# A change to a kernel

A Trainium2 kernel in Tile for eight cores. Each change is traced through the code before it is run; then its result is given, and at the end why.

## The inputs

From the reference program:

~~~python
D_MODEL = 1024
BATCH = 1
SEQ = 1024
DEPTH = 1
DILATED_PATTERNS = ((128, 1), (512, 4), (2048, 16))
N_GROUPS = len(DILATED_PATTERNS)
HEADS_PER_GROUP = 4
N_HEADS_A = N_GROUPS * HEADS_PER_GROUP
HEAD_DIM = 128
QKV_WIDTH = N_HEADS_A * HEAD_DIM
ATTN_OUT = HEADS_PER_GROUP * HEAD_DIM
CONV_DIM = D_MODEL
CONV_WIDTH = 31
D_FF = 2816
FFN_CONV_WIDTH = 3
N_BUCKETS = 32
MAX_DISTANCE = 2048
IN_WIDTH = 3 * QKV_WIDTH + 2 * CONV_DIM + 2 * D_MODEL
RMS_EPS = 1e-6
LN_EPS = 1e-5
NEG_INF = -1e30
kernel_name = "hybrid_dilated_attn_conformer_convffn"
_drawn_inputs = setup_float32
def setup_float32(seed: int = 0) -> dict:
    key = jax.random.key(0)
    ks = jax.random.split(key, 24)
    f32 = jnp.float32
    nrm = lambda k, shape, scale: jax.random.normal(k, shape, f32) * scale
    gain = lambda k, shape: 1.0 + 0.05 * jax.random.normal(k, shape, f32)
    return {
        "x": jax.random.normal(ks[0], (BATCH, SEQ, D_MODEL), f32),
        "w_in": nrm(ks[1], (DEPTH, D_MODEL, IN_WIDTH), D_MODEL ** -0.5),
        "b_gate": nrm(ks[2], (DEPTH, 2 * D_MODEL), 0.02),
        "rel_bias": nrm(ks[3], (N_BUCKETS, N_HEADS_A), 0.5),
        "w_attn_out": nrm(ks[4], (DEPTH, ATTN_OUT, D_MODEL), ATTN_OUT ** -0.5),
        "conv_dw_w": nrm(ks[5], (DEPTH, CONV_WIDTH, CONV_DIM), CONV_WIDTH ** -0.5),
        "conv_dw_b": nrm(ks[6], (DEPTH, CONV_DIM), 0.02),
        "conv_ln_g": gain(ks[7], (DEPTH, CONV_DIM)),
        "conv_ln_b": nrm(ks[8], (DEPTH, CONV_DIM), 0.02),
        "conv_pw_w": nrm(ks[9], (DEPTH, CONV_DIM, D_MODEL), CONV_DIM ** -0.5),
        "w_out": nrm(ks[10], (DEPTH, D_MODEL, D_MODEL), D_MODEL ** -0.5),
        "norm_mix_pre": gain(ks[11], (DEPTH, D_MODEL)),
        "norm_mix_post": gain(ks[12], (DEPTH, D_MODEL)),
        "norm_ffn_pre": gain(ks[13], (DEPTH, D_MODEL)),
        "norm_ffn_post": gain(ks[14], (DEPTH, D_MODEL)),
        "w_up": nrm(ks[15], (DEPTH, D_MODEL, 2 * D_FF), D_MODEL ** -0.5),
        "ffn_conv_w": nrm(ks[16], (DEPTH, FFN_CONV_WIDTH, 2 * D_FF), FFN_CONV_WIDTH ** -0.5),
        "ffn_conv_b": nrm(ks[17], (DEPTH, 2 * D_FF), 0.02),
        "w_down": nrm(ks[18], (DEPTH, D_FF, D_MODEL), D_FF ** -0.5),
    }
def setup_float32(seed=0):
    import zlib
    import numpy as np
    out = dict(_drawn_inputs(seed))
    spreads = {}
    factors = {'b_gate': 8.0, 'conv_ln_b': 3.492, 'ffn_conv_b': 3.476}
    for name, (base, spread) in spreads.items():
        noise = np.random.default_rng([zlib.crc32(name.encode()), seed]).standard_normal(out[name].shape)
        drawn = base * np.exp(spread * noise) if base else spread * noise
        out[name] = __import__('jax').numpy.asarray(drawn.astype(out[name].dtype))
    for name, factor in factors.items():
        out[name] = (out[name] * factor).astype(out[name].dtype)
    return out
def setup_inputs():
    return {k: jnp.asarray(v).astype(jnp.bfloat16) for k, v in setup_float32(0).items()}
~~~

## The kernel

This version passes the check below.

~~~python
from contextlib import ExitStack
import math
import numpy as np
import ml_dtypes
import concourse.bass as bass
import concourse.tile as tile
import concourse.replica_groups as rgs
from concourse import mybir
BF = mybir.dt.bfloat16
F32 = mybir.dt.float32
ACT = mybir.ActivationFunctionType
ALU = mybir.AluOpType
AX = mybir.AxisListType
GROUPS = [list(range(8))]
P = 128
K8 = 8
TK = 130
ARMS = 512
NPE = 13
NDV = 13
NPO = 5
NE = 5
TAGS = {
    "wglu": "xs_b", "crecv": "an", "ohs": "w_ao", "bc": "w_pw0", "tg": "sendC", "xo_h": "cs", "xo_tok": "t1", "g_post": "cs",
    "x1": "recv_c", "mixed": "hoT", "x1t": "sq", "fin": "tz", "h2": "zc", "h2n": "hoT", "nmu2": "rv", "var": "rv",
    "wd0": "w_g0", "wd1": "w_g1", "wd2": "w_g2", "wd3": "w_g3", "wd4": "w_pw0", "wd5": "w_pw1",
    "fu": "th", "accP": "th", "every0": "w_ao", "every1": "w_o0", "ft": "accD", "dg": "pT1", "R": "pe1", "hN": "xs_a", "jk0": "pe0", "jk1": "pe1",
    "wu0": "wu0", "wu1": "hT", "wu2": "xs_b", "wu3": "wk", "wu4": "wv", "wu5": "xs_a", "wu6": "wq", "wu7": "diag",
    "wu8": "wu0", "wu9": "hT", "wu10": "xs_b",
    "ac0": "qT", "ac1": "kT", "ac2": "kv0", "ad0": "vt", "ad1": "pT0", "ad2": "pT1", "ge0": "B", "ge1": "cn", "ge2": "sendC",
}
BUFS = {"sq": 2, "rv": 2}
XN = ("pe0", "pe1", "pT0", "pT1")
XW = 640
def input_shard_spec():
    return {}
def _bucket(d):
    me = 16
    df = np.maximum(d, 1).astype(np.float32)
    large = me + (np.log(df / np.float32(me)) / np.float32(math.log(2048 / me)) * np.float32(16)).astype(np.int32)
    large = np.minimum(large, 31)
    return np.where(d < me, d, large)
def _onehot():
    tab = np.zeros((33, 5 * XW), np.float32)
    for t in range(5):
        for y in range(XW):
            dl = 511 - y
            if t == 0:
                d, r = 2 * dl, 1
            elif t == 1:
                d, r = 2 * dl - 1, 1
            elif t == 2:
                d, r = 2 * dl + 1, 1
            elif t == 3:
                d, r = 2 * dl, 4
            else:
                d, r = 2 * dl, 16
            ok = d >= 0 and d % r == 0 and d // r <= 128
            tab[int(_bucket(np.array([d]))[0]) if ok else 32, t * XW + y] = 1.0
    return tab.astype(ml_dtypes.bfloat16)
def kernel(tc, ins, outs):
    nc = tc.nc
    V, S, T, G, Q = nc.vector, nc.scalar, nc.tensor, nc.gpsimd, nc.sync
    st = ExitStack()
    pid = nc.partition_id()
    par = pid % 2
    oth = (pid + 1) % 2
    slot = pid // 2
    x = ins["x"]
    w_in = ins["w_in"][0]
    out = outs[0][0]
    ident_c = nc.inline_tensor(np.eye(128).astype(ml_dtypes.bfloat16), name="ident_c")
    rev_c = nc.inline_tensor(np.eye(128)[::-1].astype(ml_dtypes.bfloat16), name="rev_c")
    oh_c = nc.inline_tensor(_onehot(), name="oh_c")
    hm = np.ones((8, 128), np.float32)
    hm[0] = 0.0
    hm_c = nc.inline_tensor(hm, name="hm_c")
    dram = st.enter_context(tc.tile_pool(name="dr", bufs=1, space=bass.MemoryType.DRAM))
    sb = st.enter_context(tc.tile_pool(name="sb", bufs=1))
    def mk(shape, dt, name, tag=None, bufs=1):
        return sb.tile(list(shape), dt, name=name, tag=TAGS.get(name, tag or name), bufs=BUFS.get(TAGS[name], 1) if name in TAGS else bufs)
    hT = mk([P, K8, 512], BF, name="hT")
    wq3 = [mk([P, K8, 3, P], BF, name="w" + c) for c in "qkv"]
    diag = mk([P, NPE, P], BF, name="diag")
    cn = mk([P, 30 + 1024], BF, name="cn")
    B = mk([P, 1408], BF, name="B")
    ident = mk([P, P], BF, name="ident")
    rev = mk([P, P], BF, name="rev")
    vecA = mk([P, 8], F32, name="vecA")
    vecB = mk([P, 32], F32, name="vecB")
    ones = mk([P, P], BF, name="ones")
    vecT = mk([P, 232], F32, name="vecT")
    xoT = mk([P, K8, TK], BF, name="xoT")
    hoT = mk([P, K8, TK], BF, name="hoT")
    recv_c = mk([P, K8, TK], BF, name="recv_c")
    recv_a = mk([P, K8, 65], BF, name="recv_a")
    hmask = mk([P, 1], F32, name="hmask")
    V.memset(ones[:], 1.0 / 1024)
    I32 = mybir.dt.int32
    MAGIC = float(0x5F3759DF)
    HS = math.sqrt(0.375)
    def rsqrt(out, v, n, name):
        y = mk([P, n], F32, name="qy" + name, tag="qy" + str(n), bufs=2)
        a = mk([P, n], F32, name="qa" + name, tag="qa" + str(n), bufs=2)
        V.tensor_scalar(out=y[:].bitcast(I32), in0=v.bitcast(I32), scalar1=-0.5, scalar2=MAGIC, op0=ALU.mult, op1=ALU.add)
        V.scalar_tensor_tensor(out=a[:], in0=y[:], scalar=HS, in1=y[:], op0=ALU.mult, op1=ALU.mult)
        V.tensor_tensor(out=a[:], in0=a[:], in1=v, op=ALU.mult)
        V.scalar_tensor_tensor(out=a[:], in0=a[:], scalar=-HS * 10.0 / 3.0, in1=a[:], op0=ALU.add, op1=ALU.mult)
        V.scalar_tensor_tensor(out=out, in0=a[:], scalar=1.875, in1=y[:], op0=ALU.add, op1=ALU.mult)
    st.enter_context(tc.manual_schedule(engines={mybir.EngineType.PE, mybir.EngineType.Activation, mybir.EngineType.DVE, mybir.EngineType.SP}))
    def rows(ap):
        return ap.rearrange("(r c) -> r c", c=P)
    xr = x[0].rearrange("(l two) d -> two l d", two=2)
    xs = mk([P, 4, 1024], BF, name="xs_a")
    wglu = mk([P, K8, 2, 2 * P], BF, name="wglu")
    wv = w_in[:, 0:4608].rearrange("(k p) (s j c) -> j p k s c", p=P, s=9, j=4)
    wg = w_in[:, 4608:6656].rearrange("(k p) (s j c) -> j p k s c", p=P, s=2, j=4)
    vec0 = mk([8, P], BF, name="vec0")
    vec1 = mk([32, P], BF, name="vec1")
    vec2 = mk([128, P], BF, name="vec2")
    vec3 = mk([96, P], BF, name="vec3")
    rbj = mk([33, 3], BF, name="rbj")
    xo_tok = mk([P, 1024], BF, name="xo_tok")
    xo_h = mk([2, 1024], BF, name="xo_h")
    ohs = mk([33, 4 * XW], BF, name="ohs")
    bc = mk([1, 4 * XW], BF, name="bc")
    big = []
    def ld(out, in_, depth=4):
        n = int(np.prod(out.shape[1:]))
        if n >= 2048:
            h = out.shape[1] // 2
            ld(out[:, 0:h, :], in_[:, 0:h, :], depth)
            ld(out[:, h:2 * h, :], in_[:, h:2 * h, :], depth)
            return
        d = Q.dma_start(out=out, in_=in_)
        if len(big) >= depth:
            tc.add_manual_dep(d.ins, big[-depth].ins.name, mybir.DependencyInfo(mybir.DependencyClass.Sync, mybir.DependencyReason.DATA), reason="bound the load backlog")
        big.append(d)
    S.dma_start(out=ident[:], in_=ident_c[:])
    S.dma_start(out=vec0[:], in_=rows(ins["norm_mix_pre"][0]))
    for n in range(4):
        ld(out=xs[:, n, :], in_=xr[bass.ds(par, 1), n * P:(n + 1) * P, :].rearrange("o l d -> (o l) d"))
    for h in range(4):
        for s in (1, 0):
            ld(out=wglu[:, 2 * h:2 * h + 2, s, :], in_=wg[bass.ds(slot, 1), :, 2 * h:2 * h + 2, s, :].rearrange("o p k c -> (o p) k c"), depth=5)
    glu_last = big[-1]
    for s in (6, 7, 8, 3, 0, 4, 1, 5, 2):
        ld(out=wq3[s // 3][:, :, s % 3, :], in_=wv[bass.ds(slot, 1), :, :, s, :].rearrange("o p k c -> (o p) k c"))
    V.memset(rbj[:], -1e30)
    G.dma_start(out=rbj[0:32, :], in_=ins["rel_bias"].rearrange("b (g j) -> j b g", j=4)[bass.ds(slot, 1), :, :].rearrange("o b g -> (o b) g"), allow_slow_non_contiguous=True)
    gl = G.dma_start(out=rev[:], in_=rev_c[:])
    tc.add_manual_dep(gl.ins, glu_last.ins.name, mybir.DependencyInfo(mybir.DependencyClass.Sync, mybir.DependencyReason.DATA), reason="the GLU weights go first")
    G.dma_start(out=ohs[:, 0:XW], in_=oh_c[:, 0:XW])
    G.dma_start(out=ohs[:, XW:2 * XW], in_=oh_c[:, :].rearrange("b (t y) -> t b y", t=5)[bass.ds(par + 1, 1), :, :].rearrange("o b y -> (o b) y"))
    G.dma_start(out=ohs[:, 2 * XW:4 * XW], in_=oh_c[:, 3 * XW:5 * XW])
    G.dma_start(out=vec1[1:32, :], in_=ins["conv_dw_w"][0].rearrange("t (j c) -> j t c", c=P)[bass.ds(pid, 1), :, :].rearrange("o t c -> (o t) c"))
    G.dma_start(out=vec1[0:1, :], in_=rows(ins["conv_dw_b"][0])[bass.ds(pid, 1), :])
    wz = mk([P, 512], BF, name="wz")
    V.memset(wz[:], 0.0)
    def warm(n, pw_):
        for _ in range(n):
            T.matmul(pw_[:], lhsT=wz[:, 0:P], rhs=wz[:], start=True, stop=True)
    ps_cm = tc.tile_pool(name="ps", bufs=1, space=bass.MemoryType.PSUM)
    ps = ps_cm.__enter__()
    def mm_ps(shape=(P, 512), dt=F32):
        return ps.tile(list(shape), dt, name="mm", tag="mm", bufs=3)
    def tr_ps(shape):
        return ps.tile(list(shape), BF, name="tr", tag="tr", bufs=1)
    tv = mm_ps([P, 8], BF)
    T.transpose(tv[:], vec0[:], ident[0:8, 0:8])
    V.tensor_copy(out=vecA[:], in_=tv[:])
    gpre = vecA[:, 0:8]
    lng = vecT[:, 0:8]
    lnb = vecT[:, 8:16]
    gpost = vecT[:, 16:24]
    bgate = vecT[:, 24:40]
    gffn = vecT[:, 40:48]
    fcw = vecT[:, 48:180]
    fcb = vecT[:, 180:224]
    dww = vecB[:, 1:32]
    dwb = mk([P, 1], F32, name="dwb")
    def vec1_cm():
        tv1 = mm_ps([P, 32], BF)
        T.transpose(tv1[:], vec1[:], ident[0:32, 0:32])
        V.tensor_scalar(out=vecB[:], in0=tv1[:], scalar1=0.5, scalar2=None, op0=ALU.mult)
        V.tensor_copy(out=dwb[:], in_=tv1[:, 0:1])
        for t0, t1_ in ((0, 6), (6, NPE)):
            G.tensor_tensor(out=diag[:, t0:t1_, :], in0=ident[:].unsqueeze(1).to_broadcast([P, t1_ - t0, P]),
                            in1=dww[:, t0:t1_].unsqueeze(2).to_broadcast([P, t1_ - t0, P]), op=ALU.mult)
    scr = dram.tile([1, 4 * XW], BF, name="scr")
    cuts = sorted(set(range(0, 4 * XW, 512)) | set(range(0, 4 * XW, XW)) | {4 * XW})
    bps = {}
    def bias_mm(h):
        bps[h] = ps.tile([P, 1536], F32, name="bps", tag="sp", bufs=1)
        for a, b in zip(cuts, cuts[1:]):
            if (a >= 1536) == (h == 1):
                g = (0, 0, 1, 2)[a // XW]
                T.matmul(bps[h][0:1, a - 1536 * h:b - 1536 * h], lhsT=rbj[:, g:g + 1], rhs=ohs[:, a:b], start=True, stop=True, skip_group_check=True)
    def bias_ev(h):
        a, b = ((0, 1536), (1536, 4 * XW))[h]
        S.copy(out=bc[0:1, a:b], in_=bps[h][0:1, 0:b - a])
    def bias_st():
        S.dma_start(out=scr[:], in_=bc[:])
    def bias_ld():
        for (c, t, tt) in ((0, 0, 1), (256, 1, 1), (512, 2, 2), (896, 3, 3)):
            n = 128 * (tt + 1)
            off = t * XW + 511 - 128 * tt - 127
            a0 = scr[0, off:off + n]
            Q.dma_start(out=B[:, c:c + n], in_=bass.AP(a0.tensor, a0.offset, [[1, P], [1, n]]))
    G.dma_start(out=xo_tok[:], in_=x[0][bass.ds(pid * 128, 128), :])
    G.dma_start(out=xo_h[:], in_=x[0][bass.ds(((pid + 7) % 8) * 128 + 126, 2), :])
    V.memset(vec2[:], 0.0)
    G.dma_start(out=vec2[0:8, :], in_=rows(ins["conv_ln_g"][0]))
    G.dma_start(out=vec2[8:16, :], in_=rows(ins["conv_ln_b"][0]))
    G.dma_start(out=vec2[16:24, :], in_=rows(ins["norm_mix_post"][0]))
    G.dma_start(out=vec2[24:40, :], in_=rows(ins["b_gate"][0]))
    G.dma_start(out=vec2[40:48, :], in_=rows(ins["norm_ffn_pre"][0]))
    fw = ins["ffn_conv_w"][0].flatten().rearrange("(r c) -> r c", c=P)
    G.dma_start(out=vec2[48:128, :], in_=fw[0:80, :])
    G.dma_start(out=vec3[0:52, :], in_=fw[80:132, :])
    G.dma_start(out=vec3[52:96, :], in_=rows(ins["ffn_conv_b"][0]))
    G.dma_start(out=hmask[:], in_=hm_c[:].rearrange("r (p o) -> r p o", o=1)[bass.ds(pid, 1), :, :].rearrange("r p o -> (r p) o"), allow_slow_non_contiguous=True)
    epsT = mk([P, 1], F32, name="epsT")
    V.memset(epsT[:], 1e-6)
    ssx = mk([P, 4], F32, name="ssx")
    rsx = mk([P, 4], F32, name="rsx")
    def sumsq(n, e):
        junk = mk([P, 1024], BF, name="junk", tag=XN[n % 4])
        if e is V:
            V.tensor_tensor_reduce(out=junk[:], in0=xs[:, n, :], in1=xs[:, n, :], op0=ALU.mult, op1=ALU.add, scale=1.0 / 1024, scalar=0.0, accum_out=ssx[:, n:n + 1])
        else:
            S.activation(out=junk[:], in_=xs[:, n, :], func=ACT.Square, scale=1.0 / 32, accum_out=ssx[:, n:n + 1])
    def rstd4():
        S.activation(out=rsx[:], in_=ssx[:], func=ACT.Abs_reciprocal_sqrt, bias=epsT[:])
    PG = {}
    c2 = mk([P, 2, 512], BF, name="c2")
    crecv = mk([P, 512], BF, name="crecv")
    kvr = mk([P, 2, 512], BF, name="kvr")
    cn2 = cn[:, 30:30 + 1024].rearrange("p (l two) -> p two l", two=2)
    tgs = {}
    def glu_ev1(b):
        pv, pg = PG[b]
        tg = tgs[b] = mk([P, 512], BF, name="tg", tag="tg", bufs=2)
        V.tensor_tensor(out=pg[:], in0=pg[:], in1=R[:], op=ALU.mult)
        S.activation(out=tg[:], in_=pg[:], func=ACT.Tanh, scale=0.5)
    def glu_ev2(b):
        pv, pg = PG[b]
        V.scalar_tensor_tensor(out=c2[:, b, :], in0=tgs[b][:], scalar=1.0, in1=pv[:], op0=ALU.add, op1=ALU.mult)
        V.tensor_tensor(out=c2[:, b, :], in0=c2[:, b, :], in1=R[:], op=ALU.mult)
    cc_cm = tc.collective(replica_groups=GROUPS, shared_outs=[crecv[:], kvr[:], recv_c[:], recv_a[:]], sems=4)
    cc = cc_cm.__enter__()
    def pair_send(i, dst, src_of):
        for arm in tc.SwitchCoreId([mybir.EngineType.Pool], n=ARMS):
            rank = arm.logical % 8
            phys = rgs.logical_to_physical_core_id(arm.logical - rank + (rank ^ 1), arm.node_id_4)
            mask = rgs.get_dma_mask_from_physical(arm.pa.phys, phys)
            assert bin(mask).count("1") == 16
            to = rgs.CoreAddress.from_physical(phys)
            cc.remote_dma(dst, src_of(rank % 2), remote_sem=cc.sems[i], pid=to.pnc, routing_id=to.rid, dma_engine_mask=mask)
        cc.wait_inc(cc.sems[i], 16, acquire=[dst])
    def a2a(i, dst, src):
        inc = cc.remote_dma_broadcast_einops(dst, src, remote_sem=cc.sems[i], rearrange="R p S f -> S p R f")
        cc.wait_inc(cc.sems[i], inc, acquire=[dst])
    qT = mk([P, 3, 512], BF, name="qT")
    kT = mk([P, 2, 512], BF, name="kT")
    kv0 = mk([P, 2, 512], BF, name="kv0")
    vt = mk([P, 2, 4, P], BF, name="vt")
    def kproj(g):
        pk = mm_ps()
        for k in range(8):
            T.matmul(pk[:], lhsT=wq3[1][:, k, g, :], rhs=hN[:, k, :], start=(k == 0), stop=(k == 7))
        S.copy(out=kv0[:, 0, :] if g == 0 else kT[:, g - 1, :], in_=pk[:])
    def qproj(g):
        pq = mm_ps()
        for k in range(8):
            T.matmul(pq[:], lhsT=wq3[0][:, k, g, :], rhs=hN[:, k, :], start=(k == 0), stop=(k == 7))
        S.mul(out=qT[:, g, :], in_=pq[:], mul=float(128 ** -0.5))
    def vproj(n):
        pvv = mm_ps()
        for k in range(8):
            T.matmul(pvv[:, 0:384], lhsT=hT[:, k, n * P:(n + 1) * P], rhs=wq3[2][:, k, :, :], start=(k == 0), stop=(k == 7))
        S.activation(out=kv0[:, 1, n * P:(n + 1) * P], in_=pvv[:, 0:128], func=ACT.Copy, scale=rsx[:, n:n + 1])
        S.activation(out=vt[:, :, n, :], in_=pvv[:, 128:384].rearrange("p (g c) -> p g c", g=2), func=ACT.Copy, scale=rsx[:, n:n + 1])
    V.memset(cn[:, 0:30], 0.0)
    pre = mk([P, 1], F32, name="pre")
    S.activation(out=pre[:], in_=epsT[:], func=ACT.Abs_reciprocal_sqrt)
    sumsq(0, S)
    sumsq(1, V)
    sumsq(2, S)
    tpa = ps.tile([P, 6, 512], BF, name="tpa", tag="sp", bufs=1)
    tpb = mm_ps([P, 2, 512], BF)
    tk = [tpb[:, k, :] for k in range(2)] + [tpa[:, k, :] for k in range(6)]
    for n in range(4):
        for k in range(8):
            T.transpose(tk[k][:, n * P:(n + 1) * P], xs[:, n, k * P:(k + 1) * P], ident[:])
    sumsq(3, S)
    rstd4()
    for k in (2, 5):
        S.activation(out=hT[:, k, :], in_=tk[k], func=ACT.Copy, scale=gpre[:, k:k + 1])
    def hev(k):
        V.tensor_scalar(out=hT[:, k, :], in0=tk[k], scalar1=gpre[:, k:k + 1], scalar2=None, op0=ALU.mult)
    for k in (0, 1, 3, 4):
        hev(k)
    dg = mk([P, 4, P], BF, name="dg")
    for n in range(4):
        V.tensor_scalar(out=dg[:, n, :], in0=ident[:], scalar1=rsx[:, n:n + 1], scalar2=1024.0, op0=ALU.mult, op1=ALU.mult)
    for k in (6, 7):
        hev(k)
    R = mk([P, 512], BF, name="R")
    pg0 = ps.tile([P, 512], F32, name="pg", tag="tr", bufs=1)
    pv0 = ps.tile([P, 512], F32, name="pv", tag="po", bufs=1)
    pg1 = mm_ps()
    pv1 = mm_ps()
    PG[0], PG[1] = (pv0, pg0), (pv1, pg1)
    def glu_mm(pp, k, s, b):
        T.matmul(pp[:], lhsT=wglu[:, k, s, b * P:(b + 1) * P], rhs=hT[:, k, :], start=(k == 0), stop=(k == 7))
    for k in range(8):
        glu_mm(pg0, k, 1, 0)
        glu_mm(pv0, k, 0, 0)
        glu_mm(pg1, k, 1, 1)
        if k == 5:
            pR = mm_ps()
            T.matmul(pR[:], lhsT=ones[:], rhs=dg[:].rearrange("p n c -> p (n c)"), start=True, stop=True)
            S.copy(out=R[:], in_=pR[:])
    for k in range(8):
        glu_mm(pv1, k, 0, 1)
    hN = mk([P, K8, 512], BF, name="hN")
    wup = ins["w_up"][0].rearrange("(k p) (s c) -> p k s c", p=P, s=2)
    wdn = ins["w_down"][0].rearrange("(k p) c -> p k c", p=P)
    WU, WD = {}, {}
    def load_up(j, b0, nb):
        w = mk([P, K8, 2, nb * P], BF, name="wu%d" % j)
        for s in range(2):
            for h in range(nb // 2):
                ld(out=w[:, :, s, h * 256:(h + 1) * 256], in_=wup[:, :, s, b0 * P + h * 256:b0 * P + (h + 1) * 256])
        for b in range(nb):
            WU[b0 + b] = (w, b * P)
    def load_down(j):
        nb = min(4, 22 - 4 * j)
        w = mk([P, nb, 1024], BF, name="wd%d" % j)
        for h in range(0, nb, 2):
            ld(out=w[:, h:h + 2, :], in_=wdn[:, 4 * j + h:4 * j + h + 2, :])
        for b in range(nb):
            WD[4 * j + b] = w[:, b, :]
    def tiles(n):
        tl = []
        lo = max(0, n - 1)
        for kk in range(lo, n + 1):
            tl.append((0, 0, kk, 0 + kk - (n - 1), 0))
        for kk in range(lo, n + 1):
            tl.append((0, 1, kk, 2 + kk - (n - 1), 3))
        for kk in range(max(0, n - 2), n + 1):
            tl.append((1, 2, kk, 4 + kk - (n - 2), 1))
        for kk in range(0, n + 1):
            tl.append((2, 3, kk, 7 + kk - (n - 3), 2))
        return tl
    KK = {0: kv0[:, 0, :], 1: kvr[:, 0, :], 2: kT[:, 0, :], 3: kT[:, 1, :]}
    VV = {0: lambda t: kv0[:, 1, t * P:(t + 1) * P], 3: lambda t: kvr[:, 1, t * P:(t + 1) * P],
          1: lambda t: vt[:, 0, t, :], 2: lambda t: vt[:, 1, t, :]}
    SP, PEX, RL, PT, NT = {}, {}, {}, {}, {}
    def scores(n):
        tl = tiles(n)
        sp = ps.tile([P, 1536], F32, name="sp", tag="sp", bufs=1)
        def runs(key):
            r = []
            for i, e in enumerate(tl):
                if r and i % 4 != 0 and key(tl[i - 1], e):
                    r[-1][1] += 1
                else:
                    r.append([i, 1])
            return r
        for i, c in runs(lambda a, b: b[3] == a[3] + 1):
            T.matmul(sp[:, i * P:(i + c) * P], lhsT=rev[:], rhs=B[:, tl[i][3] * P:(tl[i][3] + c) * P],
                     start=(i % 4 == 0), stop=False, skip_group_check=True)
        for i, c in runs(lambda a, b: b[1] == a[1] and b[2] == a[2] + 1):
            g, kr, kk = tl[i][0], tl[i][1], tl[i][2]
            T.matmul(sp[:, i * P:(i + c) * P], lhsT=qT[:, g, n * P:(n + 1) * P], rhs=KK[kr][:, kk * P:(kk + c) * P],
                     start=False, stop=True, skip_group_check=True)
        W = len(tl) * P
        nm = mk([P, 1], F32, name="nm", tag="nm", bufs=2)
        SP[n], NT[n] = sp, nm
        V.tensor_reduce(out=nm[:], in_=sp[:, 0:W], axis=AX.X, op=ALU.max, negate=True)
    def sexp(n):
        sp, nm, W = SP[n], NT[n], len(tiles(n)) * P
        pe = mk([P, 1408], BF, name="pe", tag="pe%d" % (n % 2))
        l = mk([P, 1], F32, name="l", tag="l", bufs=2)
        S.activation(out=pe[:, 0:W], in_=sp[:, 0:W], func=ACT.Exp, bias=nm[:], scale=1.0, accum_out=l[:])
        PEX[n], RL[n] = pe, l
    def pscale(n):
        W = len(tiles(n)) * P
        rl = mk([P, 1], F32, name="rl", tag="rl", bufs=2)
        V.reciprocal(out=rl[:], in_=RL[n][:])
        V.tensor_scalar(out=PEX[n][:, 0:W], in0=PEX[n][:, 0:W], scalar1=rl[:], scalar2=None, op0=ALU.mult)
    def ptr(n):
        nt = len(tiles(n))
        pT = mk([P, 11, P], BF, name="pT", tag="pT%d" % (n % 2))
        PT[n] = pT
        h = (nt + 1) // 2
        for c0, c1, w in ((0, h, 0), (h, nt, 1)):
            tp = tr_ps([P, K8, P]) if w == 0 else mm_ps([P, K8, P], BF)
            for i in range(c0, c1):
                T.transpose(tp[:, i - c0, :], PEX[n][:, i * P:(i + 1) * P], ident[:])
            if w == 0 or n != 1:
                S.copy(out=pT[:, c0:c1, :], in_=tp[:, 0:c1 - c0, :])
            else:
                V.tensor_copy(out=pT[:, c0:c1, :], in_=tp[:, 0:c1 - c0, :])
    def pvm(n):
        tl = tiles(n)
        nt = len(tl)
        po = ps.tile([P, P], F32, name="po", tag="po", bufs=1)
        for i, e in enumerate(tl):
            T.matmul(po[:], lhsT=VV[e[4]](e[2]), rhs=PT[n][:, i, :], start=(i == 0), stop=(i == nt - 1))
        (S.copy if n >= 2 else V.tensor_copy)(out=sendA[:, 2 * n:2 * n + 2, 1:65], in_=po[:].rearrange("p (r i) -> p r i", r=2))
    def conv(h):
        pc = mm_ps()
        for t in range(NPE):
            T.matmul(pc[:], lhsT=diag[:, t, :], rhs=cn[:, h * 512 + t:h * 512 + t + 512], start=(t == 0), stop=(t == NPE - 1))
        return pc
    def conv_ev(h, pc):
        V.scalar_tensor_tensor(out=sendC[:, 4 * h:4 * h + 4, 2:TK], in0=pc[:].rearrange("p (r i) -> p r i", r=4), scalar=dwb[:],
                               in1=accD[:, h * 512:(h + 1) * 512].rearrange("p (r i) -> p r i", r=4), op0=ALU.add, op1=ALU.add)
    def taps(a, b):
        for t in range(a, b):
            src = cn[:, t:t + 1024]
            if t == NPE:
                V.tensor_scalar(out=accD[:], in0=src, scalar1=dww[:, t:t + 1], scalar2=None, op0=ALU.mult)
            else:
                V.scalar_tensor_tensor(out=accD[:], in0=src, scalar=dww[:, t:t + 1], in1=accD[:], op0=ALU.mult, op1=ALU.add)
    def par_view(ap, q):
        return ap.rearrange("p (m two) -> p two m", two=2)[:, bass.ds(q, 1), :].rearrange("p o m -> p (o m)")
    def half_taps(a, b, mine):
        for t in range(a, b):
            q = par if mine == (t % 2 == 0) else oth
            o, src = par_view(accD[:], q), par_view(cn[:, t:t + 1024], q)
            if mine and t <= NPE + 1:
                V.tensor_scalar(out=o, in0=src, scalar1=dww[:, t:t + 1], scalar2=None, op0=ALU.mult)
            else:
                V.scalar_tensor_tensor(out=o, in0=src, scalar=dww[:, t:t + 1], in1=o, op0=ALU.mult, op1=ALU.add)
    ptn = [NPE + NDV]
    def ptap():
        t = ptn[0]
        ptn[0] += 1
        for h in range(2):
            hs = slice(h * 512, h * 512 + 512)
            src = cn[:, t + h * 512:t + h * 512 + 512]
            if t == NPE + NDV:
                S.activation(out=accP[:, hs], in_=src, func=ACT.Copy, scale=dww[:, t:t + 1])
            else:
                tp_ = mk([P, 512], F32, name="tp_", tag=("zc", "tz", "cs", "t1")[2 * (t % 2) + h])
                S.activation(out=tp_[:], in_=src, func=ACT.Copy, scale=dww[:, t:t + 1])
                G.tensor_tensor(out=accP[:, hs], in0=accP[:, hs], in1=tp_[:], op=ALU.add)
    def rstd_cm(pq, eps, name):
        v = mk([P, TK], F32, name="rv" + name, tag="rv", bufs=2)
        V.tensor_scalar(out=v[:], in0=pq, scalar1=eps, scalar2=None, op0=ALU.add)
        r = mk([P, TK], BF, name="rr" + name, tag="rr", bufs=2)
        rsqrt(r[:], v[:], TK, name)
        return r
    def rstd_act(pq, name):
        r = mk([P, TK], BF, name="rr" + name, tag="rr", bufs=2)
        S.activation(out=r[:], in_=pq, func=ACT.Abs_reciprocal_sqrt, bias=epsT[:])
        return r
    def bcast(r):
        return r[:].unsqueeze(1).to_broadcast([P, K8, TK])
    def ownprep1():
        tpo = tr_ps([P, K8, P])
        for k in range(8):
            T.transpose(tpo[:, k, :], xo_tok[:, k * P:(k + 1) * P], ident[:])
        S.copy(out=xoT[:, :, 2:TK], in_=tpo[:])
        tph = mm_ps([P, K8, P], BF)
        for k in range(8):
            T.transpose(tph[:, k, 0:2], xo_h[:, k * P:(k + 1) * P], ident[0:2, 0:2])
        S.activation(out=xoT[:, :, 0:2], in_=tph[:, :, 0:2], func=ACT.Copy, scale=hmask[:])
        sq = mk([P, K8, TK], BF, name="sq", tag="sq", bufs=2)
        S.activation(out=sq[:], in_=xoT[:], func=ACT.Square)
        return sq
    def ownprep1b():
        for k in range(8):
            S.activation(out=hoT[:, k, :], in_=xoT[:, k, :], func=ACT.Copy, scale=gpre[:, k:k + 1])
    def ownprep2(sq):
        pq = mm_ps()
        for k in range(8):
            T.matmul(pq[:, 0:TK], lhsT=ones[:], rhs=sq[:, k, :], start=(k == 0), stop=(k == 7))
        r0 = rstd_cm(pq[:, 0:TK], 1e-6, "0")
        V.tensor_tensor(out=hoT[:], in0=hoT[:], in1=bcast(r0), op=ALU.mult)
    def gate(o0, o1):
        for o in range(o0, o1):
            pg = mm_ps()
            for k in range(8):
                T.matmul(pg[:, 0:TK], lhsT=w_g[o // 4][:, k, (o % 4) * P:(o % 4 + 1) * P], rhs=hoT[:, k, :], start=(k == 0), stop=(k == 7))
            S.activation(out=th[:, o, :], in_=pg[:, 0:TK], func=ACT.Tanh, bias=bgate[:, o:o + 1], scale=0.5)
    def ln1():
        sqc = mk([P, K8, TK], BF, name="sqc", tag="sq", bufs=2)
        S.activation(out=sqc[:], in_=recv_c[:], func=ACT.Square)
        return sqc
    def ln1b(sqc):
        pm = mm_ps()
        for k in range(8):
            T.matmul(pm[:, 0:TK], lhsT=ones[:], rhs=recv_c[:, k, :], start=(k == 0), stop=(k == 7))
        pq2 = mm_ps()
        for k in range(8):
            T.matmul(pq2[:, 0:TK], lhsT=ones[:], rhs=sqc[:, k, :], start=(k == 0), stop=(k == 7))
        S.copy(out=mub[:], in_=pm[:, 0:TK])
        V.tensor_copy(out=mu[:], in_=pm[:, 0:TK])
        nmu2 = mk([P, TK], F32, name="nmu2")
        V.scalar_tensor_tensor(out=nmu2[:], in0=mu[:], scalar=-1.0, in1=mu[:], op0=ALU.mult, op1=ALU.mult)
        var = mk([P, TK], F32, name="var")
        V.scalar_tensor_tensor(out=var[:], in0=pq2[:, 0:TK], scalar=1e-5, in1=nmu2[:], op0=ALU.add, op1=ALU.add)
        lnv.append(var)
    lnv = []
    def lnr1():
        V.tensor_tensor(out=zc[:], in0=recv_c[:], in1=bcast(mub), op=ALU.subtract)
    def lnr2():
        rsqrt(rc[:], lnv[0][:], TK, "c")
    def ln2():
        for hs in (slice(0, 4), slice(4, 8)):
            V.tensor_tensor(out=zc[:, hs, :], in0=zc[:, hs, :], in1=rc[:].unsqueeze(1).to_broadcast([P, 4, TK]), op=ALU.mult)
        for k in (6, 7):
            S.activation(out=zc[:, k, :], in_=zc[:, k, :], func=ACT.Identity, scale=lng[:, k:k + 1], bias=lnb[:, k:k + 1])
        for h in range(2):
            for k in range(4 * h, 4 * h + 4 - 2 * h):
                V.tensor_scalar(out=zc[:, k, :], in0=zc[:, k, :], scalar1=lng[:, k:k + 1], scalar2=lnb[:, k:k + 1], op0=ALU.mult, op1=ALU.add)
            S.activation(out=tz[:, 4 * h:4 * h + 4, :], in_=zc[:, 4 * h:4 * h + 4, :], func=ACT.Tanh)
    def ln3(h):
        hs = slice(4 * h, 4 * h + 4)
        V.scalar_tensor_tensor(out=cs[:, hs, :], in0=tz[:, hs, :], scalar=1.0, in1=zc[:, hs, :], op0=ALU.add, op1=ALU.mult)
    def an_cp():
        V.tensor_copy(out=an[:].rearrange("p s (i two) -> p s two i", two=2), in_=recv_a[:].rearrange("p (s two) i -> p s two i", two=2))
    def pw():
        for b0 in (0, 3, 6):
            b1 = min(8, b0 + 3)
            py = mm_ps((P, 3, TK))
            for h in range(2):
                for o in range(b0, b1):
                    for k in range(4 * h, 4 * h + 4):
                        T.matmul(py[:, o - b0, :], lhsT=w_pw[k // 4][:, k % 4, o * P:(o + 1) * P], rhs=cs[:, k, :],
                                 start=(k == 0 and o == b0), stop=(k == 7), skip_group_check=True)
            if b0 == 3:
                an_cp()
            V.scalar_tensor_tensor(out=t1[:, b0:b1, :], in0=th[:, 8 + b0:8 + b1, :], scalar=1.0, in1=py[:, 0:b1 - b0, :], op0=ALU.add, op1=ALU.mult)
    glu_ev1(0)
    glu_ev1(1)
    glu_ev2(0)
    glu_ev2(1)
    pair_send(0, crecv[:], lambda p: c2[:, 1 - p, :])
    sendA = mk([P, 8, 65], BF, name="sendA")
    sendC = mk([P, 8, TK], BF, name="sendC")
    V.memset(sendA[:, 0, 0:1], 0.0)
    V.memset(sendC[:, 0, 0:2], 0.0)
    S.copy(out=cn2[:, bass.ds(par, 1), :].rearrange("p o l -> p (o l)"), in_=c2[:, bass.ds(par, 1), :].rearrange("p o l -> p (o l)"))
    bias_mm(0)
    bias_ev(0)
    vec1_cm()
    vproj(0)
    for k in range(8):
        V.tensor_tensor(out=hN[:, k, :], in0=hT[:, k, :], in1=R[:], op=ALU.mult)
    accD = mk([P, 1024], F32, name="accD")
    half_taps(NPE, NPE + NE, True)
    vproj(1)
    bias_mm(1)
    bias_ev(1)
    bias_st()
    vproj(2)
    S.copy(out=cn2[:, bass.ds(oth, 1), :].rearrange("p o l -> p (o l)"), in_=crecv[:])
    vproj(3)
    kproj(0)
    w_g = [mk([P, K8, 512], BF, name="w_g%d" % i) for i in range(4)]
    w_pw = [mk([P, 4, 1024], BF, name="w_pw%d" % i) for i in range(2)]
    w_ao = mk([P, 4, 1024], BF, name="w_ao")
    w_o = [mk([P, 4, 1024], BF, name="w_o%d" % i) for i in range(2)]
    wgt = w_in[:, 6656:8704].rearrange("(k p) c -> p k c", p=P)
    for i in range(4):
        for h in range(2):
            ld(out=w_g[i][:, 4 * h:4 * h + 4, :], in_=wgt[:, 4 * h:4 * h + 4, i * 512:(i + 1) * 512])
        if i == 0:
            bias_ld()
    for i in range(2):
        for h in range(2):
            ld(out=w_pw[i][:, 2 * h:2 * h + 2, :], in_=ins["conv_pw_w"][0].rearrange("(k p) c -> p k c", p=P)[:, 4 * i + 2 * h:4 * i + 2 * h + 2, :])
    for h in range(2):
        ld(out=w_ao[:, 2 * h:2 * h + 2, :], in_=ins["w_attn_out"][0].rearrange("(k p) c -> p k c", p=P)[:, 2 * h:2 * h + 2, :])
    for i in range(2):
        for h in range(2):
            ld(out=w_o[i][:, 2 * h:2 * h + 2, :], in_=ins["w_out"][0].rearrange("(k p) c -> p k c", p=P)[:, 4 * i + 2 * h:4 * i + 2 * h + 2, :])
    for j in range(3):
        load_up(j, 2 * j, 2)
    half_taps(NPE, NPE + NE, False)
    taps(NPE + NE, NPE + 6)
    pair_send(1, kvr[:], lambda p: kv0[:])
    accP = mk([P, 1024], F32, name="accP")
    ptap()
    qproj(0)
    ptap()
    sq0 = ownprep1()
    mu = mk([P, TK], F32, name="mu")
    mub = mk([P, TK], BF, name="mub")
    rc = mk([P, TK], BF, name="rc")
    kproj(1)
    ptap()
    taps(NPE + 6, NPE + 8)
    tvc = tr_ps([P, 224])
    T.transpose(tvc[:, 0:128], vec2[:], ident[:])
    T.transpose(tvc[:, 128:224], vec3[:], ident[0:96, 0:96])
    V.tensor_copy(out=vecT[:, 0:224], in_=tvc[:])
    gffb = mk([P, 8], BF, name="gffb")
    V.tensor_copy(out=gffb[:], in_=tvc[:, 40:48])
    V.tensor_scalar(out=vecT[:, 0:40], in0=vecT[:, 0:40], scalar1=0.5, scalar2=None, op0=ALU.mult)
    qproj(1)
    ownprep1b()
    ownprep2(sq0)
    kproj(2)
    ptap()
    qproj(2)
    ptap()
    for j in (3, 4):
        load_up(j, 2 * j, 2)
    taps(NPE + 8, NPE + 10)
    scores(0)
    sexp(0)
    pc0 = conv(0)
    taps(NPE + 10, NPE + 12)
    scores(1)
    sexp(1)
    pscale(0)
    taps(NPE + 12, NPE + NDV)
    V.tensor_tensor(out=accD[:], in0=accD[:], in1=accP[:], op=ALU.add)
    th = mk([P, 16, TK], BF, name="th")
    cs = mk([P, K8, TK], BF, name="cs")
    t1 = mk([P, K8, TK], BF, name="t1")
    zc = mk([P, K8, TK], BF, name="zc", tag="zc", bufs=1)
    tz = mk([P, K8, TK], BF, name="tz", tag="tz", bufs=1)
    conv_ev(0, pc0)
    pc1 = conv(1)
    ptr(0)
    conv_ev(1, pc1)
    V.tensor_copy(out=sendC[:, 1:8, 0:2], in_=sendC[:, 0:7, 128:130])
    a2a(2, recv_c[:], sendC[:])
    pscale(1)
    pvm(0)
    gate(0, 2)
    scores(2)
    ptr(1)
    gate(2, 4)
    sexp(2)
    pvm(1)
    gate(4, 6)
    load_down(0)
    sqc = ln1()
    pscale(2)
    scores(3)
    ln1b(sqc)
    ptr(2)
    gate(6, 7)
    sexp(3)
    pvm(2)
    lnr1()
    pscale(3)
    lnr2()
    gate(7, 9)
    ptr(3)
    load_down(1)
    load_up(5, 10, 2)
    gate(9, 11)
    pvm(3)
    S.copy(out=sendA[:, 1:8, 0:1], in_=sendA[:, 0:7, 64:65])
    a2a(3, recv_a[:], sendA[:])
    cc_cm.__exit__(None, None, None)
    ln2()
    gate(11, 14)
    ln3(0)
    ln3(1)
    gate(14, 16)
    S.activation(out=pre[:], in_=epsT[:], func=ACT.Abs_reciprocal_sqrt)
    load_down(2)
    load_up(6, 12, 2)
    load_up(7, 14, 2)
    load_down(3)
    an = mk([P, 4, TK], BF, name="an")
    pw()
    g_post = mk([P, 1024], BF, name="g_post")
    Q.dma_start(out=g_post[:], in_=ins["norm_ffn_post"][0:1, :].to_broadcast([P, 1024]))
    mixed = mk([P, K8, TK], BF, name="mixed")
    t2 = mk([P, K8, TK], BF, name="t2", tag="tz", bufs=1)
    for b0 in (0, 3, 6):
        b1 = min(8, b0 + 3)
        py = mm_ps((P, 3, TK))
        for o in range(b0, b1):
            for k in range(4):
                T.matmul(py[:, o - b0, :], lhsT=w_ao[:, k, o * P:(o + 1) * P], rhs=an[:, k, :], start=(k == 0), stop=(k == 3))
        V.scalar_tensor_tensor(out=t2[:, b0:b1, :], in0=th[:, b0:b1, :], scalar=1.0, in1=py[:, 0:b1 - b0, :], op0=ALU.add, op1=ALU.mult)
        V.tensor_tensor(out=mixed[:, b0:b1, :], in0=t1[:, b0:b1, :], in1=t2[:, b0:b1, :], op=ALU.add)
    ones4 = mk([P, P], BF, name="ones4")
    V.memset(ones4[:], 0.25 / 1024)
    wm = ps.tile([P, 512], F32, name="warm", tag="tr", bufs=1)
    pr = ps.tile([P, 512], F32, name="pr", tag="po", bufs=1)
    po2 = [mm_ps() for b in range(3)]
    sqo = mk([P, K8, TK], BF, name="sqo", tag="sq", bufs=2)
    for b in range(3):
        b0, b1 = 3 * b, min(8, 3 * b + 3)
        for ks in (range(6), range(6, 8)):
            for o in range(b0, b1):
                for k in ks:
                    T.matmul(po2[b][:, (o - b0) * TK:(o - b0 + 1) * TK], lhsT=w_o[k // 4][:, k % 4, o * P:(o + 1) * P], rhs=mixed[:, k, :],
                             start=(k == 0 and o == b0), stop=(k == 7), skip_group_check=True)
        S.activation(out=sqo[:, b0:b1, :], in_=po2[b][:, 0:(b1 - b0) * TK].rearrange("p (o t) -> p o t", t=TK), func=ACT.Square)
        for o in range(b0, b1):
            V.tensor_scalar(out=t1[:, o, :], in0=po2[b][:, (o - b0) * TK:(o - b0 + 1) * TK], scalar1=gpost[:, o:o + 1], scalar2=None, op0=ALU.mult)
        V.tensor_scalar(out=t1[:, b0:b1, 0:2], in0=t1[:, b0:b1, 0:2], scalar1=hmask[:], scalar2=None, op0=ALU.mult)
    for k in range(8):
        T.matmul(pr[:, 0:TK], lhsT=ones4[:], rhs=sqo[:, k, :], start=(k == 0), stop=(k == 7))
    warm(9, wm)
    r1 = rstd_act(pr[:, 0:TK], "1")
    x1 = mk([P, K8, TK], BF, name="x1")
    sq2 = mk([P, K8, TK], BF, name="sq2", tag="sq", bufs=2)
    h2 = mk([P, K8, TK], BF, name="h2", tag="zc", bufs=1)
    HS2 = (slice(0, 4), slice(4, 8))
    rb = r1[:].unsqueeze(1).to_broadcast([P, 4, TK])
    for hs in HS2:
        V.tensor_tensor(out=t1[:, hs, :], in0=t1[:, hs, :], in1=rb, op=ALU.mult)
    for hs in HS2:
        V.tensor_tensor(out=x1[:, hs, :], in0=t1[:, hs, :], in1=xoT[:, hs, :], op=ALU.add)
        S.activation(out=sq2[:, hs, :], in_=x1[:, hs, :], func=ACT.Square)
    for hs in HS2:
        V.tensor_tensor(out=h2[:, hs, :], in0=x1[:, hs, :], in1=gffb[:, hs].unsqueeze(2).to_broadcast([P, 4, TK]), op=ALU.mult)
    RAW = 2
    h2n = mk([P, K8, TK], BF, name="h2n")
    every = [mk([P, 4, 1024], BF, name="every%d" % i) for i in range(2)]
    x1t = mk([P, 1024], BF, name="x1t")
    ps_cm.__exit__(None, None, None)
    ps2 = st.enter_context(tc.tile_pool(name="ps2", bufs=1, space=bass.MemoryType.PSUM))
    py = [ps2.tile([P, 512], F32, name="py%d" % c, tag="big%d" % c, bufs=1) for c in range(2)]
    FA = {}
    R2 = {}
    PU = {}
    def up_mm(i):
        w, co = WU[i]
        if i < 20:
            pu = ps2.tile([P, 2, TK], F32, name="pu", tag="pu", bufs=5)
            PU[i] = [pu[:, 0, :], pu[:, 1, :], pu]
        else:
            PU[i] = [ps2.tile([P, 2, TK], F32, name="pu", tag="pu", bufs=5)[:, 0, :] for s in range(2)]
        for s in range(2):
            for k in range(8):
                T.matmul(PU[i][s], lhsT=w[:, k, s, co:co + P], rhs=(h2 if i < RAW else h2n)[:, k, :], start=(k == 0), stop=(k == 7))
    def up_r2(i):
        V.tensor_tensor(out=PU[i][2][:], in0=PU[i][2][:], in1=R2[0][:].unsqueeze(1).to_broadcast([P, 2, TK]), op=ALU.mult)
    def up_ac(i):
        ac = [mk([P, P], F32, name="a%s%d" % ("cd"[s], i % 3)) for s in range(2)]
        FA[i] = ac
        for s in range(2):
            ch = s * 22 + i
            S.activation(out=ac[s][:], in_=PU[i][s][:, 2:TK], func=ACT.Identity, bias=fcb[:, ch:ch + 1], scale=fcw[:, 88 + ch:89 + ch])
        for s, t in ((0, 1), (1, 1), (0, 0), (1, 0)) if i < 20 else ((0, 1), (0, 0), (1, 1), (1, 0)):
            ch = s * 22 + i
            V.scalar_tensor_tensor(out=ac[s][:], in0=PU[i][s][:, t:t + P], scalar=fcw[:, t * 44 + ch:t * 44 + ch + 1], in1=ac[s][:], op0=ALU.mult, op1=ALU.add)
    def up_blk(i):
        up_mm(i)
        up_ac(i)
    def act_blk(i):
        ac = FA[i]
        ge = mk([P, P], F32, name="ge%d" % (i % 3))
        S.activation(out=ge[:], in_=ac[0][:], func=ACT.Gelu_apprx_tanh)
        f = mk([P, P], BF, name="f", tag="f", bufs=5)
        (G if i < 21 else V).tensor_tensor(out=f[:], in0=ge[:], in1=ac[1][:], op=ALU.mult)
        FA[i] = f
    def down_blk(i):
        for c in range(2):
            T.matmul(py[c][:], lhsT=FA[i][:], rhs=WD[i][:, c * 512:(c + 1) * 512], start=(i == 0), stop=(i == 21))
    LAG = 4
    up_mm(0)
    pr2 = ps2.tile([P, 512], F32, name="pr2", tag="st", bufs=1)
    for k in range(8):
        T.matmul(pr2[:, 0:TK], lhsT=ones[:], rhs=sq2[:, k, :], start=(k == 0), stop=(k == 7))
    R2[0] = rstd_act(pr2[:, 0:TK], "2")
    up_mm(1)
    V.tensor_tensor(out=h2n[:], in0=h2[:], in1=bcast(R2[0]), op=ALU.mult)
    up_r2(0)
    up_r2(1)
    up_ac(0)
    S.activation(out=pre[:], in_=epsT[:], func=ACT.Gelu_apprx_tanh)
    up_ac(1)
    for i in range(22):
        if i >= RAW:
            up_blk(i)
        if i == 6:
            tpx = ps2.tile([P, K8, P], BF, name="tpx", tag="st", bufs=1)
            for k in range(8):
                T.transpose(tpx[:, k, :], x1[:, k, 2:TK], ident[:])
            S.copy(out=x1t[:], in_=tpx[:].rearrange("p k c -> p (k c)"))
        if i >= 1:
            act_blk(i - 1)
        if i >= LAG:
            down_blk(i - LAG)
        if i in (1, 3, 5):
            load_up(8 + i // 2, 16 + (i // 2) * 2, 2)
            if i < 5:
                load_down(4 + i // 2)
    act_blk(21)
    S.activation(out=pre[:], in_=epsT[:], func=ACT.Abs_reciprocal_sqrt)
    sst = mk([P, 1], F32, name="sst")
    ssy = mk([P, 2], F32, name="ssy")
    ft = mk([P, 2, 512], F32, name="ft")
    for i0, i1 in ((22 - LAG, 21), (21, 22)):
        for c in range(2):
            for i in range(i0, i1):
                T.matmul(py[c][:], lhsT=FA[i][:], rhs=WD[i][:, c * 512:(c + 1) * 512], start=False, stop=(i == 21))
    for c in range(2):
        jk = mk([P, 512], BF, name="jk%d" % c)
        S.activation(out=jk[:], in_=py[c][:], func=ACT.Square, scale=1.0 / 32, accum_out=ssy[:, c:c + 1])
        V.tensor_tensor(out=ft[:, c, :], in0=py[c][:], in1=g_post[:, c * 512:(c + 1) * 512], op=ALU.mult)
        if c == 0:
            V.tensor_scalar(out=sst[:], in0=ssy[:, 0:1], scalar1=1e-6, scalar2=None, op0=ALU.add)
    ry = mk([P, 1], F32, name="ry")
    S.activation(out=ry[:], in_=ssy[:, 1:2], func=ACT.Abs_reciprocal_sqrt, bias=sst[:])
    fin = mk([P, 1024], BF, name="fin")
    fu = mk([P, 512], BF, name="fu")
    S.activation(out=fu[:], in_=ft[:, 1, :], func=ACT.Copy, scale=ry[:])
    V.scalar_tensor_tensor(out=fin[:, 0:512], in0=ft[:, 0, :], scalar=ry[:], in1=x1t[:, 0:512], op0=ALU.mult, op1=ALU.add)
    V.tensor_tensor(out=fin[:, 512:1024], in0=fu[:], in1=x1t[:, 512:1024], op=ALU.add)
    POOL, SPE = mybir.EngineType.Pool, mybir.EngineType.SP
    orow = out.rearrange("(r p) f -> p r f", p=P)
    with tc.collective(replica_groups=GROUPS, shared_outs=[every[0][:], every[1][:]], sems=7) as cc:
        for arm in tc.SwitchCoreId([POOL, SPE], n=ARMS):
            node = arm.node_id_4
            rank = arm.logical % 8
            base = arm.logical - rank
            phys = [rgs.logical_to_physical_core_id(base + r, node) for r in range(8)]
            mask = [rgs.get_dma_mask_from_physical(phys[r], phys[0]) for r in range(8)]
            if rank != 0:
                to = rgs.CoreAddress.from_physical(phys[0])
                cc.remote_dma(every[rank // 4][:, rank % 4, :], fin[:], remote_sem=cc.sems[rank - 1], pid=to.pnc, routing_id=to.rid, dma_engine_mask=mask[rank])
            else:
                cc.wait_entry_barrier(synchronizes=[every[0][:], every[1][:]])
                Q.dma_start(out=orow[:, 0, :], in_=fin[:])
                for r in (1, 2, 4, 5, 6, 3, 7):
                    e = every[r // 4][:, r % 4, :]
                    cc.wait_inc(cc.sems[r - 1], bin(mask[r]).count("1"), acquire=[e])
                    Q.dma_start(out=orow[:, r, :], in_=e)
    st.close()
~~~

## The check

Each version is built for the chip and then run in the instruction-level simulator with its race detector on. The run must end, and the outputs must be finite and agree with the reference within bounds. A version can fail by a data race, a semaphore race, a deadlock, NaN or inf, wrong values, a read of memory that it has not written, or a refusal by the build. The simulator fills memory that was never written with NaN and refuses most reads of bytes that still belong to an earlier tile. Tile gives a tile its slot at its first write; tiles of one tag take their slots in the order in which the code first writes them, while other ready work may be reordered; a deadlock over slots is found when the kernel is built. The race detector takes semaphore waits and drains, with what follows from them, as order. Queue order serves between TensorE's matmuls and transposes, except in the row-tile case below; on another engine it does not order a compute instruction's write after an earlier compute instruction's read, whatever the distance. It also counts as data races, when nothing orders them, two engines on one PSUM bank and 32-partition quadrant, reads included; two matmuls from different row tiles of one tiling mode into one bank and quadrant; and two Pool instructions in which different Q7 cores both read or both write the same 16 partitions, the cores being counted from each operand's start partition. A wait on an engine's compute instruction covers its earlier compute instructions. Most reads of SBUF or PSUM bytes last written under another tensor's name are refused, padding included.

## Change 1, to the kernel above

~~~diff
--- before.py
+++ after.py
@@ -481,6 +481,8 @@
         for k in range(8):
             T.matmul(pq[:, 0:TK], lhsT=ones[:], rhs=sq[:, k, :], start=(k == 0), stop=(k == 7))
         r0 = rstd_cm(pq[:, 0:TK], 1e-6, "0")
+        return r0
+    def ownprep3(r0):
         V.tensor_tensor(out=hoT[:], in0=hoT[:], in1=bcast(r0), op=ALU.mult)
     def gate(o0, o1):
         for o in range(o0, o1):
@@ -606,22 +608,24 @@
     V.tensor_scalar(out=vecT[:, 0:40], in0=vecT[:, 0:40], scalar1=0.5, scalar2=None, op0=ALU.mult)
     qproj(1)
     ownprep1b()
-    ownprep2(sq0)
+    taps(NPE + 8, NPE + 9)
+    r0 = ownprep2(sq0)
+    taps(NPE + 9, NPE + 10)
+    ownprep3(r0)
     kproj(2)
     ptap()
     qproj(2)
     ptap()
     for j in (3, 4):
         load_up(j, 2 * j, 2)
-    taps(NPE + 8, NPE + 10)
+    taps(NPE + 10, NPE + 11)
     scores(0)
     sexp(0)
     pc0 = conv(0)
-    taps(NPE + 10, NPE + 12)
+    taps(NPE + 11, NPE + NDV)
     scores(1)
     sexp(1)
     pscale(0)
-    taps(NPE + 12, NPE + NDV)
     V.tensor_tensor(out=accD[:], in0=accD[:], in1=accP[:], op=ALU.add)
     th = mk([P, 16, TK], BF, name="th")
     cs = mk([P, K8, TK], BF, name="cs")
@@ -640,35 +644,35 @@
     scores(2)
     ptr(1)
     gate(2, 4)
+    sqc = ln1()
     sexp(2)
     pvm(1)
-    gate(4, 6)
     load_down(0)
-    sqc = ln1()
+    gate(4, 5)
+    ln1b(sqc)
+    gate(5, 6)
     pscale(2)
     scores(3)
-    ln1b(sqc)
     ptr(2)
-    gate(6, 7)
+    gate(6, 8)
+    lnr2()
+    lnr1()
     sexp(3)
     pvm(2)
-    lnr1()
     pscale(3)
-    lnr2()
-    gate(7, 9)
+    gate(8, 10)
     ptr(3)
+    ln2()
     load_down(1)
     load_up(5, 10, 2)
-    gate(9, 11)
+    gate(10, 13)
     pvm(3)
     S.copy(out=sendA[:, 1:8, 0:1], in_=sendA[:, 0:7, 64:65])
     a2a(3, recv_a[:], sendA[:])
     cc_cm.__exit__(None, None, None)
-    ln2()
-    gate(11, 14)
     ln3(0)
     ln3(1)
-    gate(14, 16)
+    gate(13, 16)
     S.activation(out=pre[:], in_=epsT[:], func=ACT.Abs_reciprocal_sqrt)
     load_down(2)
     load_up(6, 12, 2)
~~~

### Trace

1. Hunks in order.
 - (a) `ownprep2` now ends with `return r0`; a new `ownprep3(r0)` holds the `hoT` multiply. Touches `hoT`, tag `rr`.
 - (b) Tap ranges are re-cut around `ownprep2`/`ownprep3`, before `scores(0)` and before `scores(1)`. Touches `accD`, `cn`, `dww`.
 - (c) `ln1()` moves ahead of `sexp(2)`. Touches `recv_c`, tag `sq`.
 - (d) `ln1b(sqc)` moves between `gate(4, 5)` and `gate(5, 6)`, ahead of `pscale(2)` and `scores(3)`. Touches PSUM tag `mm`, tag `rv`, `mu`, `mub`.
 - (e) `lnr2()` now precedes `lnr1()`, both ahead of `sexp(3)`. Touches `rc`, `zc`, tags `qy130`/`qa130`.
 - (f) `ln2()` moves after `ptr(3)`, inside the first collective. Touches `zc`, `tz`.
 - (g) Gate ranges are re-cut; `load_down(0)` now sits before `gate(4, 5)`.

2. Are all taps and gates still done exactly once? `NPE` = 13 and `NDV` = 13. Before the hunk, `half_taps` covers 13..17, then `taps(18, 19)`, then 19..20. The new pieces are 21, 22, 23, then `taps(24, 26)`, which is 24 and 25. Taps 26..30 belong to `ptap`, called five times as before. None of the moved pieces starts at `t == NPE`, so each accumulates. Gates run 0-2, 2-4, 4-5, 5-6, 6-8, 8-10, 10-13, 13-16: sixteen, each once. Both counts hold, and `accD` is complete before `accD += accP`.

3. Are names and lifetimes sound in (a)? `rstd_cm` adds eps from `pq` into `rv0` and runs `rsqrt` into `rr0`. `r0 = ownprep2(sq0)` binds that tile, and `ownprep3(r0)` passes it to `bcast`. No other code in the kernel's scope uses `r0`. `hoT` is written by `ownprep1b()` on ScalarE beforehand, and the first reader is `gate(0, 2)`, later. Tag `rr` has two slots; its next tile is `r1`, far on. One DVE tap now stands between producing `r0` and using it, which reads only `cn` and `accD`. The `pq` bank is freed by the first `rstd_cm` instruction.

4. Can ScalarE, now blocked on `recv_c` before `sexp(2)`, close a cycle? `sqc` reads `recv_c`, acquired by `a2a(2, recv_c[:], sendC[:])`. That send needs `conv_ev(0)`, `conv_ev(1)` and the halo copy into `sendC`, all written earlier in the text: the PE conv, DVE taps and `accP`. None of these needs `sexp(2)` or anything behind it on any core. The `sendA` path to `a2a(3)` does need `sexp(2)`, so it now follows `a2a(2)`; `a2a(2)` does not need `a2a(3)` anywhere. The order is one-way, so cores may wait longer but not for ever.

 `sqc` takes the second slot of tag `sq`, since `sq0` took the first. Its readers come in `ln1b`, and the next user of the tag is `sqo`.

5. Do the three `mm` banks rotate without a cycle after (d)? Number them: gate 4 takes slot a, `pm` b, `pq2` c, gate 5 a, the second part of `ptr(2)` b, gate 6 c, gate 7 a.
 - Gate 5 needs the gate 4 Tanh on ScalarE, ahead of `S.copy(out=mub[:]...)`.
 - `ptr(2)` on b needs the `mub` copy and the DVE `mu` copy; both precede the ScalarE copies of `ptr(2)`.
 - Gate 6 on c needs `var` on DVE, which is ahead of `pscale(2)`.
 DVE in that region runs: reduce of `scores(2)`, copy of `ptr(1)`, copy of `pvm(1)`, `mu`, `nmu2`, `var`, `pscale(2)`, reduce of `scores(3)`. `pscale(2)` needs `sexp(2)`, ahead of gate 4's Tanh on ScalarE. `scores(3)` needs tag `sp` freed by `sexp(2)`, also done earlier. Every wait points backward.

 `mu` and `mub` both read bank b from two engines; Tile's bank tracking orders a same-bank pair on one tile, which the language rules state as automatic.

6. Tag `rv` has two slots with first writes `rv0`, `nmu2`, `var`. `var` needs `rv0` released; its last reader is `rsqrt` in `ownprep2`, emitted well before. `var` then lives until `lnr2`. No later tile of that tag appears in the printed lines.

7. Does swapping `lnr1` and `lnr2` read something unset? `lnr2` reads `lnv[0][:]`; the list is filled in `ln1b`, traced earlier, so the Python index is valid. It writes `rc`, with fresh `qyc`/`qac` in the second slots. `lnr1` reads `recv_c` and `mub`, both written. The two share no operand, so the values do not change with the order.

 `zc` shares its tag with `tp_` from `ptap`; those Pool reads feed `accP`, whose sum precedes `conv_ev(0)`. So `zc` gets the slot.

8. Does `ln2` inside the collective touch a shared output or jam ScalarE? It reads `zc`, `rc`, `lng` and `lnb` and writes `zc` and `tz`; the shared outputs are `crecv`, `kvr`, `recv_c` and `recv_a`. DVE order is `pscale(3)`, two half multiplies, k = 0..3, then k = 4, 5. ScalarE order is copies of `ptr(3)`, Identity on k = 6, 7, Tanh of half 0, Tanh of half 1, then gates 10..12 and the `pvm(3)` copy. Half 0 needs DVE k = 0..3; half 1 needs k = 4, 5 and ScalarE's own 6, 7. DVE waits on nothing behind those. The first `mm` bank reused by gate 10 is freed by a Tanh or copy emitted before `ln2`.

 `tz` takes tag `tz` after `tp_`; `t2` and `fin` follow in the same order as written. `ln3` comes later with `cs`, whose earlier `tp_` and `xo_h` are finished.

9. Does any weight slot get overwritten early or wait forward? `load_down(0)` uses `w_g0`, needing gates 0..3, all emitted before it. `load_down(1)` uses `w_g1`, needing gates 4..7, complete before `gate(8, 10)`. `load_down(2)` and `load_down(3)` follow `gate(13, 16)`. `load_up(5)` takes tag `xs_a` from `hN`, last read by `qproj(2)`. The SP queue never waits on a gate emitted after the load.

10. Are same-engine overwrites or scores buffers disturbed? `pe0` for `sexp(2)` needs `ptr(0)`; `pe1` for `sexp(3)` needs `ptr(1)`; both precede. `pT0` for `ptr(2)` needs `pvm(0)`, `pT1` for `ptr(3)` needs `pvm(1)`. `po` for `pvm(2)` needs the DVE copy of `pvm(1)`, ahead of `ln1b`. Semaphores of moved instructions are generated by Tile, and no explicit `wait_inc` moves relative to its send.

11. Weighing: the change is a reordering with no new operand form, shape or value. The riskiest new access is ScalarE's read of `recv_c` ahead of `sexp(2)`, closed by `cc.wait_inc(cc.sems[i], inc, acquire=[dst])` in `a2a(2, ...)`, whose inputs are all earlier. No fault was found; the forecast is that it passes.

Verdict before the run: it passes the check (chance of passing: 93 in 100).

### Result

The version passed the check.

## Why change 1 passed

A near version read memory that it had not written, or went out of bounds:

~~~text
concourse.bass_interp.WorkerFailure: Worker process crashed during simulation: 1 (exit code 1), 2 (exit code 1), 3 (exit code 1), 4 (exit code 1), 7 (exit code 1)
Worker 1 raised RuntimeError: Attempt to read data for sbuf tensor hoT_120 (id: 20) accessed memory that's uninitialized
(The other workers' errors are in this exception's `raised`, and on stderr.)
~~~

From that version to this one:

~~~diff
--- before.py
+++ after.py
@@ -608,4 +608,5 @@
     V.tensor_scalar(out=vecT[:, 0:40], in0=vecT[:, 0:40], scalar1=0.5, scalar2=None, op0=ALU.mult)
     qproj(1)
+    ownprep1b()
     taps(NPE + 8, NPE + 9)
     r0 = ownprep2(sq0)
~~~

The place that the near version breaks is the in-place multiply that the change moves into `ownprep3`: `V.tensor_tensor(out=hoT[:], in0=hoT[:], in1=bcast(r0), op=ALU.mult)`. It reads `hoT` before any gate does. The only earlier writer of those bytes is `ownprep1b()`, whose eight ScalarE copies, k = 0..7, fill `hoT[:, k, :]` from `xoT` and `gpre`. The later tiles `mixed` and `h2n` reuse the tag under other names and cannot serve.

In this version `ownprep1b()` still stands after `qproj(1)`, ahead of `r0 = ownprep2(sq0)` and `ownprep3(r0)`. Tile therefore orders the multiply after the copies.

The near version differs by that one call. The function is defined but never called there, so the multiply reads `hoT` before anything has written it. The message says so: an attempt to read `hoT_120` that "accessed memory that's uninitialized". It names the tensor, not the reading instruction; the multiply is the likely one, being the first read in the text.

The rule that a tile must be written before it is read comes from the check's statement and the message. What a chip would read there was not run.

The trace in hindsight. Step 3 decided the point that the near version breaks, by naming `ownprep1b()` as the writer of `hoT`. Two details there are false. "the first reader is `gate(0, 2)`": the first reader is the multiply in `ownprep3`, which has `in0=hoT[:]`. "which reads only `cn` and `accD`": the tap also reads `dww[:, t:t+1]` as its scalar. Neither alters the outcome, since `dww` is written in `vec1_cm()` much earlier.

Step 11 ranked the read of `recv_c` as riskiest, while the near version failed on `hoT`. The pass settles, for the build and the simulator, the slot and bank orders of steps 5 to 10.

To carry over. When a helper that updates a buffer in place is split or moved, check that the call filling that buffer under the same name still stands before it; the update itself is the first read.
